# A change to a kernel

A Trainium2 kernel in Tile. Each change is traced through the code before it is run; then its result is given, and at the end why.

## The inputs

From the reference program:

~~~python
D_MODEL = 1024
BATCH = 1
SEQ = 2048
DEPTH = 1
CTX_LEN = 256
GRID_W = 64
D_CONV = D_MODEL
CONV_K = 3
D_LSTM = D_MODEL
N_HEADS = 8
HEAD_DIM = D_LSTM // N_HEADS
CHUNK = 64
EPS = 1e-6
F_BIAS_LO = 3.0
F_BIAS_HI = 6.0
STATE_COLS = 3 * D_LSTM + 4 * N_HEADS
N_IN = STATE_COLS + 2 * D_LSTM + 4 * D_CONV + 2 * D_MODEL
kernel_name = "hybrid_conv_mlstm_prefix_block"
_drawn_inputs = setup_inputs
def setup_inputs(seed: int = 0) -> dict:
    key = jax.random.key(seed)
    ks = jax.random.split(key, 17)
    nrm = lambda k, shape, s: jax.random.normal(k, shape, jnp.float32) * s
    b_in = nrm(ks[8], (DEPTH, N_IN), 0.02)
    f_bias = jnp.linspace(F_BIAS_LO, F_BIAS_HI, N_HEADS, dtype=jnp.float32)
    og = 3 * D_LSTM
    b_in = b_in.at[:, og + N_HEADS:og + 2 * N_HEADS].add(f_bias)
    b_in = b_in.at[:, og + 3 * N_HEADS:og + 4 * N_HEADS].add(f_bias)
    return {
        "x": nrm(ks[0], (BATCH, SEQ, D_MODEL), 1.0),
        "c": nrm(ks[1], (BATCH, D_MODEL), 1.0),
        "ctx": nrm(ks[2], (BATCH, CTX_LEN, D_MODEL), 1.0),
        "c_ctx": nrm(ks[3], (D_MODEL,), 1.0),
        "w_ada": nrm(ks[4], (DEPTH, D_MODEL, 3 * D_MODEL), 0.5 * D_MODEL ** -0.5),
        "b_ada": nrm(ks[5], (DEPTH, 3 * D_MODEL), 0.02),
        "g_norm": 1.0 + nrm(ks[6], (DEPTH, D_MODEL), 0.02),
        "w_in": nrm(ks[7], (DEPTH, D_MODEL, N_IN), D_MODEL ** -0.5),
        "b_in": b_in,
        "w_conv": nrm(ks[9], (DEPTH, CONV_K, D_CONV), CONV_K ** -0.5),
        "b_conv": nrm(ks[10], (DEPTH, D_CONV), 0.02),
        "g_head": 1.0 + nrm(ks[11], (DEPTH, D_LSTM), 0.02),
        "w_pa": nrm(ks[12], (DEPTH, D_CONV, D_MODEL), D_CONV ** -0.5),
        "w_pb": nrm(ks[13], (DEPTH, D_LSTM, D_MODEL), D_LSTM ** -0.5),
        "w_out": nrm(ks[14], (DEPTH, D_MODEL, D_MODEL), D_MODEL ** -0.5),
        "b_out": nrm(ks[15], (DEPTH, D_MODEL), 0.02),
        "g_final": 1.0 + nrm(ks[16], (D_MODEL,), 0.02),
    }
def setup_inputs(seed=0):
    import zlib
    import numpy as np
    out = dict(_drawn_inputs(seed))
    spreads = {}
    factors = {'ctx': 55.024,
     'c_ctx': 63.592,
     'b_ada': 3.985,
     'g_norm': 8.0,
     'b_conv': 200.0,
     'g_head': 200.0,
     'b_out': 200.0,
     'g_final': 21.858,
     'w_pb': 5.897}
    for name, (base, spread) in spreads.items():
        noise = np.random.default_rng([zlib.crc32(name.encode()), seed]).standard_normal(out[name].shape)
        drawn = base * np.exp(spread * noise) if base else spread * noise
        out[name] = __import__('jax').numpy.asarray(drawn.astype(out[name].dtype))
    for name, factor in factors.items():
        out[name] = (out[name] * factor).astype(out[name].dtype)
    return out
~~~

## The kernel

This version passes the check below. Parts that the changes do not touch are left out, as marked.

~~~python
from contextlib import ExitStack
import concourse.bass as bass
import concourse.tile as tile
from concourse import mybir
from concourse.masks import make_identity
from concourse._compat import with_exitstack
F32 = mybir.dt.float32
FR = mybir.dt.float32r
BF = mybir.dt.bfloat16
AF = mybir.ActivationFunctionType
OP = mybir.AluOpType
PSUM = bass.MemoryType.PSUM
DRAM = bass.MemoryType.DRAM
P = 128
D = 1024
NK = 8
L = 2048
T = 1024
NC = T // P
LC = 256
NH = 8
# ... lines 22 to 24 left out
C_Q, C_K, C_V, C_G = 0, 1024, 2048, 3072
C_O, C_ZB, C_BA, C_CA, C_XA, C_ZA, C_GA, C_GB = [3104 + 1024 * i for i in range(8)]
class _Part:
    def __init__(self, owner, part):
        self.owner, self.part = owner, part
# ... lines 30 to 32 left out
def hybrid_kernel(ctx: ExitStack, tc, x, c, ctxt, c_ctx, w_ada, b_ada, g_norm, w_in, b_in,
# ... lines 34 to 36 left out
    ctxt = ctxt[0]
    w_ada = w_ada[0]
    w_in = w_in[0]
    w_pa, w_pb, w_out = w_pa[0], w_pb[0], w_out[0]
    out = out[0]
    cp = ctx.enter_context(tc.tile_pool(name="cp", bufs=1))
    rp = ctx.enter_context(tc.tile_pool(name="rp", bufs=1))
    wp = ctx.enter_context(tc.tile_pool(name="wp", bufs=2))
    tp = ctx.enter_context(tc.tile_pool(name="tp", bufs=2))
    pd = ctx.enter_context(tc.tile_pool(name="pd", bufs=3, space=PSUM))
    pm = ctx.enter_context(tc.tile_pool(name="pm", bufs=1, space=PSUM))
    dp = ctx.enter_context(tc.tile_pool(name="dp", bufs=1, space=DRAM))
    ctx.enter_context(tc.manual_schedule(engines={mybir.EngineType.PE}))
    W2 = (512, 512)
    S2 = [slice(0, 512), slice(512, 1024)]
    uid = [0]
    def nm(s):
        uid[0] += 1
        return f"{s}_{uid[0]}"
    def reg(r, i, shape, dt=F32):
        return rp.tile(shape, dt, tag=f"r{r}_{i}", name=nm(f"r{r}_{i}"))
    def r3():
        return rp.tile([P, 8, T], F32, tag="big", name=nm("big"))
    def t2k(shape=None, dt=F32):
        return tp.tile(shape or [P, 512], dt, tag="t2k", name=nm("t2k"), bufs=3)
    def dense_ps():
        return pd.tile([P, 512], F32, tag="pd", name=nm("pd"))
    def small_ps(shape=None):
        return pm.tile(shape or [P, 512], F32, tag="pa", name=nm("pa"), bufs=2)
    ld = nc.sync
    def drain(g):
        for _ in g:
            pass
    def gap(n):
        for _ in range(n):
            yield
    def chain(*gs):
        for g in gs:
            yield from g
    def inter(bg, fg, ratio):
        acc = 0.0
        for _ in fg:
            acc += ratio
            while acc >= 1.0:
                acc -= 1.0
                next(bg, None)
    def mix(bg, fg, ratio):
        inter(bg, fg, ratio)
        drain(bg)
    bi = b_in[0]
    vec0 = tp.tile([16, P], F32, tag="hf", name="vec0", bufs=1)
    for r0, src in ((0, c[0]), (8, c_ctx)):
        ld.dma_start(vec0[r0:r0 + 8, :], src.rearrange("(r q) -> r q", q=P))
    ident = cp.tile([P, P], F32, name="ident")
# ... lines 91 to 93 left out
    zero = cp.tile([P, 16], F32, name="zero")
# ... lines 95 to 108 left out
    for r0, n, src in [(88, 8, g_norm[0]), (0, 24, bi[0:3072]), (24, 64, bi[3104:11296])]:
        nc.gpsimd.dma_start(vec1[r0:r0 + n, :], src.rearrange("(r q) -> r q", q=P))
    vec2 = t2k([P, P])
# ... lines 112 to 114 left out
    for r0, n, src in rows2:
        nc.gpsimd.dma_start(vec2[r0:r0 + n, :], src.rearrange("(r q) -> r q", q=P))
    gbias = cp.tile([P, 32], F32, name="gbias")
    nc.gpsimd.dma_start(gbias, bass.AP(tensor=bi.tensor, offset=bi.offset + C_G, ap=[[0, P], [1, 32]]))
    pv = small_ps()
    nc.tensor.transpose(pv[:, 0:16], vec0, ident[0:16, 0:16])
    sc_t = cp.tile([P, 16], F32, name="sc_t")
    sc = cp.tile([P, 16], F32, name="sc")
    nc.scalar.activation(sc_t, pv[:, 0:16], AF.Tanh, scale=0.5)
    nc.vector.scalar_tensor_tensor(sc, sc_t, 1.0, pv[:, 0:16], op0=OP.add, op1=OP.mult)
    nc.vector.tensor_scalar(sc, sc, 0.5, None, op0=OP.mult)
# ... lines 126 to 152 stand in the diff
            cols1 = cp.tile([P, 96], F32, name="cols1")
            nc.vector.tensor_copy(cols1, pv[:, 0:96])
# ... lines 155 to 168 stand in the diff
    nc.vector.tensor_tensor(gsc, gsc, b_(cols1[:, 88:96]), op=OP.mult)
    nc.vector.tensor_tensor(shift, adac[:, 0:8, 0:2], b_(cols2[:, 0:8]), op=OP.add)
    hcols = cp.tile([P, 88], F32, name="hcols")
    nc.vector.tensor_scalar(hcols, cols1[:, 0:88], 0.5, None, op0=OP.mult)
    qcols = cp.tile([P, 8], F32, name="qcols")
    nc.vector.tensor_scalar(qcols, cols1[:, 0:8], QS, None, op0=OP.mult)
    ghq = cp.tile([P, 8], F32, name="ghq")
    nc.vector.tensor_scalar(ghq, cols2[:, 56:64], 0.25, None, op0=OP.mult)
    def bcol(col):
        j = col // P if col < C_G else 24 + (col - C_O) // P
        return cols1[:, j:j + 1]
    def hcol(col):
        j = col // P if col < C_G else 24 + (col - C_O) // P
        return hcols[:, j:j + 1]
    hxd = dp.tile([NK, P, T], F32, name="hxd")
    hxsd = dp.tile([2, NK, P, T], F32, name="hxsd")
    def rstd(dst, ss, n):
# ... lines 186 to 225 stand in the diff
        cols = [(j, n, sum(widths[:j])) for j, n in enumerate(widths)]
        for grp in ([cols] if by_k else [[c_] for c_ in cols]):
            pss = [dense_ps() for _ in grp]
            for k in range(NK):
                for pi, (ww, xx) in enumerate(((wh, xh), (wh, xl), (wl, xh))):
# ... lines 231 to 245 stand in the diff
            nc.vector.tensor_copy(gw[:, :, 64 + 16 * b:80 + 16 * b], zero[:, None, :].to_broadcast([P, NK, 16]))
        split(gw[:, :, 0:32], gw[:, :, 32:64], g32)
        return gw
    def gates(key, gw, xs, widths, nch):
        n = 8 * nch
        pg = small_ps()
        o = 0
        for w in widths:
            ps = dense_ps()
            for k in range(NK):
# ... lines 256 to 270 stand in the diff
        fg = tp.tile([P, 2, 8, nch], F32, tag="gtmp", name=nm("fg"), bufs=3)
        for d in range(2):
            for t, dst in ((0, ig), (1, fg)):
                b0 = d * 16 + t * 8
                nc.vector.tensor_tensor(dst[:, d], pgv[:, d, t], gbias[:, b0:b0 + 8, None].to_broadcast([P, 8, nch]),
                                        op=OP.add)
        e = tp.tile([P, 2, 8, nch], F32, tag="gtmp", name=nm("e"), bufs=3)
        fl, el = [t.rearrange("p d h c -> p (d h c)") for t in (fg, e)]
        nc.vector.scalar_tensor_tensor(el, fl, -1.0, fl, op0=OP.mult, op1=OP.max)
# ... lines 280 to 286 stand in the diff
            pb = small_ps()
            nc.tensor.matmul(pb[:, 0:n], tri[d], fgf, start=True, stop=True)
            nc.tensor.matmul(pb[:, n:2 * n], ones, fgf, start=True, stop=True)
            bb = tp.tile([P, 2, n], F32, tag="bb", name=nm("bb"), bufs=3)
            nc.scalar.copy(bb.rearrange("p a n -> p (a n)"), pb[:, 0:2 * n])
# ... lines 292 to 298 stand in the diff
            nc.tensor.transpose(pt[0:n, 0:P], res[d]["a"], ident)
            ar = tp.tile([64, P], F32, tag="ar", name=nm("ar"), bufs=1)
            nc.scalar.copy(ar[0:n, :], pt[0:n, 0:P])
            cm = tp.tile([64, P], F32, tag="cm", name=nm("cm"), bufs=3)
            if d == 0:
                nc.vector.tensor_tensor_scan(cm[0:n, :], ar[0:n, :], ar[0:n, :], -BIG, op0=OP.max, op1=OP.max)
            else:
# ... lines 306 to 312 stand in the diff
            pt = small_ps()
            nc.tensor.transpose(pt[:, 0:n], am.to_broadcast([n, P]), ident[0:n, 0:n])
            amb = tp.tile([P, n], F32, tag="amb", name=nm("amb"), bufs=3)
            nc.scalar.copy(amb, pt[:, 0:n])
            res[d].update(cm=cm, amb=amb)
        gt[key] = res
        yield
    mcarry = []
    for d in range(2):
        t = cp.tile([P, 8], F32, name=f"mcarry{d}")
        nc.vector.memset(t, 0.0)
        mcarry.append(t)
    def gate_finish(key, d, half):
# ... lines 326 to 328 left out
        ml = tp.tile([P, 8, nch], F32, tag="gtmp", name=nm("ml"), bufs=3)
# ... lines 330 to 333 left out
        for i, ch in enumerate(order):
            nxt = mp[:, :, order[i + 1]] if i + 1 < nch else mcarry[d]
            nc.vector.tensor_tensor(ml[:, :, ch], mp[:, :, ch], amb[:, :, ch], op=OP.max)
            nc.vector.tensor_tensor(nxt, ml[:, :, ch], bl[:, :, ch], op=OP.add)
        mpf = mp.rearrange("p h c -> p (h c)")
        mlf = ml.rearrange("p h c -> p (h c)")
        dec = cp.tile([P, n], F32, name=nm("dec"))
        nc.vector.tensor_tensor(dec, mpf, mlf, op=OP.subtract)
        nc.scalar.activation(dec, dec, AF.Exp)
        wk = cp.tile([P, n], F32, name=nm("wk"))
        nc.vector.tensor_tensor(wk, g["a"], mlf, op=OP.subtract)
        nc.scalar.activation(wk, wk, AF.Exp)
# ... lines 346 to 352 stand in the diff
        nc.vector.tensor_copy(mpc, pt[0:n, 0:1])
        mr = g["cm"]
        nc.vector.tensor_scalar(mr, g["cm"], mpc, None, op0=OP.max)
        wr = tp.tile([64, P], F32, tag="ar", name=nm("wr"), bufs=1)
# ... lines 357 to 363 stand in the diff
        nc.vector.tensor_tensor(em, pt[:, 0:n], g["bb"][:, 0, :], op=OP.add)
        nc.scalar.activation(em, em, AF.Exp, scale=-1.0)
        g["em"] = em
        yield
    ktd = dp.tile([NH, P, T], F32, name="ktd")
    ktokd = dp.tile([NH, P, NC, P], F32, name="ktokd")
    vtokd = dp.tile([NH, P, NC, 129], F32, name="vtokd")
    cbd = dp.tile([NH, P, NC, 129], F32, name="cbd")
    std = [dp.tile([NH, P, 129], F32, name=f"std{d}") for d in range(2)]
    def tok_tiles(src, dst, c0, m):
        pt = small_ps()
        for i in range(m):
            nc.tensor.transpose(pt[:, i * P:(i + 1) * P], src[:, (c0 + i) * P:(c0 + i + 1) * P], ident)
            yield
        nc.scalar.copy(dst[:, c0:c0 + m, 0:P], pt[:, 0:m * P].rearrange("p (c d) -> p c d", d=P))
    def update(new, old, ktok, vtok, wk, dec, tag="pu"):
        vw = tp.tile([P, 129], F32, tag="vw", name=nm("vw"))
        nc.gpsimd.tensor_scalar(vw, vtok, wk, None, op0=OP.mult)
        pu = pm.tile([P, 129], F32, tag=tag, name=nm(tag), bufs=1 if tag == "pu" else 2)
        nc.tensor.matmul(pu, ktok, vw, start=True, stop=True)
        if old is None:
            nc.vector.tensor_copy(new, pu)
        else:
            nc.vector.scalar_tensor_tensor(new, old, dec, pu, op0=OP.mult, op1=OP.add)
    def cstate():
        return tp.tile([P, 129], F32, tag="cst", name=nm("cst"), bufs=3)
    def bwd_step(g, h, ch, ktok, vtok, cb, new=None, tag="pu"):
        j = h * NC + ch
        update(cb[:, ch - 1, :] if new is None else new, cb[:, ch, :], ktok[:, ch, :], vtok[:, ch, :],
               g["wk"][:, j:j + 1], g["dec"][:, j:j + 1], tag)
    def to_sb(dst, col, eng=None):
        def evac(j, ps, s):
            nc.scalar.activation(dst[:, s], ps, AF.Identity, bias=bcol(col))
        return evac
# ... lines 398 to 404 stand in the diff
            res.append(t)
        res.append(cx)
    def b1_scan(h, R, res):
        kT, vT, cx = res
        tkc = reg(R, 14, [P, 2, 2, 129])
        ktc, vtc = tkc[:, 0, :, 0:P], tkc[:, 1]
        ktok = reg(R, 7 + h % 2, [P, NC, P])
        vtok = reg(R, 9 + h % 2, [P, NC, 129])
        cb = reg(R, 11, [P, NC, 129])
        nc.gpsimd.memset(vtc[:, :, P:P + 1], 1.0)
        nc.gpsimd.memset(vtok[:, :, P:P + 1], 1.0)
        yield from tok_tiles(cx[:, 0, :], ktc, 0, 2)
        yield from tok_tiles(cx[:, 1, :], vtc, 0, 2)
        def ctx_scan(d):
            g = gt["C"][d]
            order = (0, 1) if d == 0 else (1, 0)
            mid = cstate()
            j = h * 2 + order[0]
            update(mid, None, ktc[:, order[0], :], vtc[:, order[0], :], g["wk"][:, j:j + 1], None, "pn")
            yield
            fin = cstate() if d == 0 else cb[:, NC - 1, :]
            j = h * 2 + order[1]
            update(fin, mid, ktc[:, order[1], :], vtc[:, order[1], :], g["wk"][:, j:j + 1], g["dec"][:, j:j + 1], "pn")
            yield
# ... lines 429 to 436 stand in the diff
        for ch in range(7, 3, -1):
            bwd_step(g, h, ch, ktok, vtok, cb, None, "pn")
            yield
            next(rest)
            yield
# ... lines 442 to 448 stand in the diff
            yield
        fin = cstate()
        bwd_step(g, h, 0, ktok, vtok, cb, fin, "pn")
        yield
        ld.dma_start(std[1][h], fin)
        ld.dma_start(ktd[h], kT)
        ld.dma_start(ktokd[h], ktok)
        ld.dma_start(vtokd[h], vtok)
        ld.dma_start(cbd[h], cb)
    def head_dense(h, half, R, hx, res):
        p2 = h % 2
        kT = reg(R, 2 + p2, [P, T])
        vT = None
        if half == 0:
            yield from proj(w_in, C_K + h * P, hx, to_sb(kT, C_K + h * P))
            vT = reg(R, 6, [P, T])
            yield from proj(w_in, C_V + h * P, hx, to_sb(vT, C_V + h * P))
        else:
            ld.dma_start(kT, ktd[h])
        qT = reg(R, 0 + p2, [P, T])
        def evac_q(j, ps, s):
            nc.scalar.activation(qT[:, s], ps, AF.Identity, bias=qcols[:, h:h + 1], scale=QS)
        yield from proj(w_in, C_Q + h * P, hx, evac_q)
        G = reg(R, 4 + p2, [P, T])
        co, cz = C_O + h * P, C_ZB + h * P
        def evac_o(j, ps, s):
# ... lines 475 to 489 left out
    def scan(h, half, R, hd, y, ms):
        qT, kT, vT, G = hd
        g = gt["AB"[half]]
        ktok = reg(R, 7 + h % 2, [P, NC, P])
        vtok = reg(R, 9 + h % 2, [P, NC, 129])
# ... lines 495 to 497 left out
        if half == 0:
# ... lines 499 to 511 left out
            drain(rest)
# ... lines 513 to 520 left out
        def load_mw(i):
            mw = mws[i] = reg(R, 13 + i % 2, [P, 2, 2, 2 * P])
            src = mwd[half]
# ... lines 524 to 530 left out
        def start(ch):
            j = h * NC + ch
            cc = ch % 2
# ... lines 534 to 542 left out
            pt = ms[0][:, 1, cc]
# ... lines 544 to 565 left out
        for ch in range(NC):
# ... lines 567 to 576 left out
            pt, qw = sp.pop(ch)
            pn = pm.tile([P, 2, 129], F32, tag="pn", name=nm("pn"), bufs=2)
            for d in range(2):
                nc.tensor.matmul(pn[:, d, :], pt[:, d, :], vtok[:, ch, :], start=True, stop=False)
                yield
                st = cf if d == 0 else cb[:, ch, :]
# ... lines 583 to 595 left out
            hf = tp.tile([P, P], F32, tag="hf", name=nm("hf"), bufs=1)
            hbc = ms[1][:, ch % 4, :]
            nc.scalar.activation(hf, pn[:, 0, 0:P], AF.Copy, scale=rd[:, 0:1])
            nc.vector.scalar_tensor_tensor(hbc, pn[:, 1, 0:P], rd[:, 1:2], hf, op0=OP.mult, op1=OP.add)
            nc.scalar.activation(hf, hbc, AF.Square, accum_out=ssq[:, ch:ch + 1])
            rstd(rsq[:, ch:ch + 1], ssq[:, ch:ch + 1], P)
            nc.gpsimd.tensor_scalar(hbc, hbc, rsq[:, ch:ch + 1], None, op0=OP.mult)
            if ch == 3:
                pend.append(finish(0))
        pend.append(finish(4))
        if half == 0:
            ld.dma_start(std[0][h], cf)
    mad = dp.tile([NK, P, T], F32, name="mad")
    sgd = dp.tile([NK, P, T], F32, name="sgd")
    def conv_slab(n, R, hx, cv, ya):
# ... lines 611 to 617 stand in the diff
                                 scale=cols2[:, 40 + n:41 + n])
            u3 = u[:, s].rearrange("p (r i) -> p r i", i=64)
            v3 = v[:, s].rearrange("p (r i) -> p r i", i=64)
            nc.vector.scalar_tensor_tensor(v3[:, :, 1:64], u3[:, :, 0:63], cols2[:, 32 + n:33 + n], v3[:, :, 1:64],
# ... lines 622 to 628 stand in the diff
            nc.vector.tensor_scalar(z[:, s], ps, bcol(cz), 0.5, op0=OP.add, op1=OP.mult)
            nc.vector.scalar_tensor_tensor(z[:, s], tz, 1.0, z[:, s], op0=OP.add, op1=OP.mult)
            nc.vector.tensor_tensor(v[:, s], v[:, s], z[:, s], op=OP.mult)
        yield from proj(w_in, cz, hx, evac_z)
        yh = reg(R, n, [P, T], FR)
        yl = reg(R, 8 + n, [P, T], FR)
        def evac_b(j, ps, s):
            nc.vector.scalar_tensor_tensor(v[:, s], ps, bcol(cb_), v[:, s], op0=OP.add, op1=OP.mult)
            split(yh[:, s], yl[:, s], v[:, s])
        yield from proj(w_in, cb_, hx, evac_b)
        ya[0].append(yh)
        ya[1].append(yl)
    def sig_slab(col, hx, dst, after=None, by_k=False):
        def evac(j, ps, s):
# ... lines 643 to 648 left out
    def conv_branch(R, hx, cv):
# ... lines 650 to 652 left out
        for n in range(NK):
# ... lines 654 to 656 left out
            def evac(j, ps, s):
# ... lines 658 to 665 left out
    class LoadedHx:
        def __init__(self, R, half):
            self.R, self.half, self.t = R, half, {}
        def tile(self, k, part):
            if k not in self.t:
                self.t[k] = reg(self.R, k, [P, T], FR), reg(self.R, 8 + k, [P, T], FR)
                if self.half == 0:
                    wr = wp.tile([P, T], F32, tag="wr", name=nm("hxr"))
                    ld.dma_start(wr, hxd[k])
                    split(*self.t[k], wr)
                else:
                    for p in range(2):
                        nc.gpsimd.dma_start(self.t[k][p], hxsd[p, k])
            return self.t[k][part]
        def parts(self):
            return tuple(_Part(self, p) for p in range(2))
# ... lines 682 to 696 stand in the diff
            yield
            ba = b_ada[0]
            t = t2k()
            ld.dma_start(t, bass.AP(tensor=ba.tensor, offset=ba.offset + 2048 + j * 512, ap=[[0, P], [1, 512]]))
            nc.vector.tensor_tensor(t, pg, t, op=OP.add)
            ld.dma_start(rowd[0, :, S2[j]], t)
            bo = t2k()
            ld.dma_start(bo, bass.AP(tensor=b_out.tensor, offset=b_out.offset + j * 512, ap=[[0, P], [1, 512]]))
            nc.vector.tensor_tensor(bo, bo, t, op=OP.mult)
            ld.dma_start(rowd[1, :, S2[j]], bo)
            for _ in range(4):
                yield
    def load_wo(R, k, wo):
        wr = wp.tile([P, D], F32, tag="wr", name=nm("wor"))
# ... lines 711 to 714 left out
    def pb_branch(R, yb, mg, wo):
        for n in range(NK):
            if n > 0:
                load_wo(R, n - 1, wo)
            def evac(j, ps, s):
# ... lines 720 to 723 left out
                nc.gpsimd.tensor_tensor(mg[:, n, s], mg[:, n, s], sgt, op=OP.add)
            yield from proj(w_pb, n * P, yb, evac)
        load_wo(R, NK - 1, wo)
    def output(half, R, wo, mg):
        gate_t = reg(R, 5, [P, D])
        gb_t = reg(R, 6, [P, D])
        gf_t = reg(R, 7, [P, D])
        ld.dma_start(gate_t, rowd[0])
        ld.dma_start(gb_t, rowd[1])
        ld.dma_start(gf_t, bass.AP(tensor=g_final.tensor, offset=g_final.offset, ap=[[0, P], [1, D]]))
        xts = {}
        def start(i):
            mh = wp.tile([P, NK, P], FR, tag="wh", name=nm("mh"))
            ml = wp.tile([P, NK, P], FR, tag="wl", name=nm("ml"))
            c = slice(i * P, (i + 1) * P)
            if i < 2:
                split(mh[:, 0:7], ml[:, 0:7], mg[:, 0:7, c])
                split(mh[:, 7:8], ml[:, 7:8], mg[:, 7:8, c])
            else:
                split(mh, ml, mg[:, :, c])
            xt = reg(R, 13 + i % 3, [P, D])
            ld.dma_start(xt, x[half * T + i * P:half * T + (i + 1) * P, :])
            nc.gpsimd.tensor_tensor(xt, xt, gb_t, op=OP.add)
            if i % 2:
                pss = [pm.tile([P, 512], F32, tag="pn", name=nm("po"), bufs=2) for _ in range(2)]
            else:
                pss = [dense_ps() for _ in range(2)]
            xts[i] = mh, ml, xt, pss
        def mm(i, ks, js):
            mh, ml, _, pss = xts[i]
            for k in ks:
                for pi, (a, b) in enumerate(((mh, wo[0]), (mh, wo[1]), (ml, wo[0]))):
                    for j in js:
                        nc.tensor.matmul(pss[j], a[:, k, :], b[k][:, S2[j]],
                                         start=(k == 0 and pi == 0), stop=(k == NK - 1 and pi == 2))
                        yield
        def end(i):
            _, _, xt, pss = xts.pop(i)
            ss = tp.tile([P, 2], F32, tag="ss", name=nm("ss"), bufs=4)
            for j in range(2):
                s = S2[j]
                t = t2k()
                nc.vector.tensor_tensor(t, pss[j], gate_t[:, s], op=OP.mult)
                nc.vector.tensor_tensor(xt[:, s], xt[:, s], t, op=OP.add)
                junk = t2k([P, 512], BF)
                nc.scalar.activation(junk, xt[:, s], AF.Square, accum_out=ss[:, j:j + 1])
            rs = tp.tile([P, 1], F32, tag="rs", name=nm("rs"), bufs=4)
            nc.gpsimd.tensor_tensor(rs, ss[:, 0:1], ss[:, 1:2], op=OP.add)
            rstd(rs, rs, D)
            row = half * T + i * P
            for j in range(2):
# ... lines 775 to 780 stand in the diff
        yield from mm(0, range(7), (0, 1))
        yield from mm(1, range(7), (0, 1))
        for i in range(2):
            yield from mm(i, (7,), (0, 1))
            end(i)
        for i in range(2, NC):
            start(i)
            if i < NC - 1:
                yield from mm(i, A, (0, 1))
            else:
                yield from mm(i, A, (0,))
                yield from mm(i, A, (1,))
            end(i)
# ... lines 794 to 840 stand in the diff
        cv = r3()
        bg = conv_branch(WR, hx, cv)
        if half == 0:
            gw = load_gate_w(WR)
            def early():
                yield from last
                yield from gates("A", gw, hx, W2, NC)
# ... lines 848 to 853 stand in the diff
        y = r3()
        res = []
        drain(head_dense(0, half, WR, hx, res))
        ms = (reg(WR, 15, [P, 2, 2, 2, P]), reg(WR, 12, [P, 8, P]))
        for h in range(NH):
            nxt = []
            if h + 1 < NH:
                bg = head_dense(h + 1, half, WR, hx, nxt)
                mix(bg, scan(h, half, WR, res, y, ms), 3 if half == 0 else 2.5)
            else:
                bg = gb_slabs(hx)
                mix(bg, chain(scan(h, half, WR, res, y, ms), (None for _ in range(8)), run_pend()), 3)
            res = nxt
# ... lines 867 to 871 left out
        mg = r3()
        wo = ([], [])
        drain(pb_branch(HR, yb, mg, wo))
        drain(output(half, WR, wo, mg))
# ... lines 876 to 878 left out
def kernel(**inputs):
# ... lines 880 to 886 left out
    for name in _INS:
        a = _np.ascontiguousarray(inputs[name])
        arrays[f"in_{name}_dram"] = a
        args.append(nc.dram_tensor(f"in_{name}_dram", a.shape, _mybir.dt.from_np(a.dtype),
                                   kind="ExternalInput").ap())
    for i, (shape, dtype) in enumerate(_OUTS):
        dt = _mybir.dt.from_np(_np.dtype(dtype))
        args.append(nc.dram_tensor(f"out_{i}_dram", shape, dt, kind="ExternalOutput").ap())
# ... lines 895 to 898 left out
~~~

## The check

Each version is built for the chip and then run in the instruction-level simulator with its race detector on. The run must end, and the outputs must be finite and agree with the reference within bounds. A version can fail by a data race, a semaphore race, a deadlock, NaN or inf, wrong values, a read of memory that it has not written, or a refusal by the build. The simulator fills memory that was never written with NaN and refuses most reads of bytes that still belong to an earlier tile. Tile gives a tile its slot at its first write; tiles of one tag take their slots in the order in which the code first writes them, while other ready work may be reordered; a deadlock over slots is found when the kernel is built.

## Change 1, to the kernel above

~~~diff
--- before.py
+++ after.py
@@ -126,27 +126,30 @@
     def split(hi, lo, raw):
         nc.scalar.copy(hi, raw)
         nc.vector.tensor_tensor(lo, raw, hi.bitcast(F32), op=OP.subtract)
-    c4 = wp.tile([P, NK, P], FR, tag="wr", name="c4")
-    nc.vector.tensor_copy(c4.rearrange("p k (a b) -> p (k a) b", b=16),
-                          zero[:, None, :].to_broadcast([P, NK * 8, 16]))
     scv = sc.rearrange("p (s k) -> p k s", s=2)
-    split(c4[:, :, 0:2], c4[:, :, 2:4], scv)
+    strip = []
+    for i in range(2):
+        st = reg(0, 12 + i, [P, 4, 140], FR)
+        nc.vector.tensor_copy(st.rearrange("p k (a b) -> p k a b", b=14),
+                              zero[:, None, None, 0:14].to_broadcast([P, 4, 10, 14]))
+        split(st[:, :, 12:14], st[:, :, 14:16], scv[:, 4 * i:4 * i + 4])
+        strip.append(st)
     shift = cp.tile([P, 8, 2], F32, name="shift")
     gsc = cp.tile([P, 8, 2], F32, name="gsc")
-    pss = [dense_ps(), dense_ps()] + [pm.tile([P, 512], F32, tag="pn", name=nm("pada"), bufs=2) for _ in range(2)]
-    pc_ = small_ps()
+    pada = small_ps()
     for q in range(2):
         for k in range(NK):
             i = q * NK + k
             wt = reg(1, i, [P, 1024])
             ld.dma_start(wt, w_ada[k * P:(k + 1) * P, q * 1024:(q + 1) * 1024])
-            wh = reg(0, 2 * (i % 7), [P, 1024], FR)
-            wl = reg(0, 2 * (i % 7) + 1, [P, 1024], FR)
+            wh = reg(0, 2 * (i % 6), [P, 1024], FR)
+            wl = reg(0, 2 * (i % 6) + 1, [P, 1024], FR)
             split(wh, wl, wt)
             for j in range(2):
+                o = 12 - 4 * (2 * q + j)
                 for pi, ww in enumerate((wh, wl)):
-                    nc.tensor.matmul(pss[2 * q + j], c4[:, k, :], ww[:, j * 512:(j + 1) * 512],
-                                     start=(k == 0 and pi == 0), stop=(k == NK - 1 and pi == 1))
+                    nc.tensor.matmul(pada, strip[k // 4][:, k % 4, o:o + P], ww[:, j * 512:(j + 1) * 512],
+                                     start=(i + j + pi == 0), stop=(i == 15 and j + pi == 2))
         if q == 0:
             pv = small_ps()
             nc.tensor.transpose(pv[:, 0:P], vec1, ident)
@@ -155,14 +158,14 @@
             nc.tensor.transpose(pv[:, P:2 * P], vec2, ident)
             cols2 = cp.tile([P, 64], F32, name="cols2")
             nc.vector.tensor_copy(cols2, pv[:, P:P + 64])
-        for j in range(2):
-            row = t2k([P, 512])
-            (nc.scalar.copy if j else nc.vector.tensor_copy)(row[0:4, :], pss[2 * q + j][0:4, :])
-            for r in range(4):
-                i = q * 8 + j * 4 + r
-                nc.tensor.transpose(pc_[:, 4 * i:4 * i + 4], row[0:4, r * P:(r + 1) * P], ident[0:4, 0:4])
+    row = t2k([P, 512])
+    nc.vector.tensor_copy(row[0:16, :], pada[0:16, :])
+    pc_ = small_ps()
+    for r in range(4):
+        nc.tensor.transpose(pc_[:, 16 * r:16 * r + 16], row[0:16, r * P:(r + 1) * P], ident[0:16, 0:16])
     adac = t2k([P, 16, 4])
-    nc.vector.tensor_copy(adac.rearrange("p k s -> p (k s)"), pc_[:, 0:64])
+    nc.vector.tensor_copy(adac.rearrange("p (m r) s -> p m r s", r=4),
+                          pc_[:, 0:64].rearrange("p (r m s) -> p m r s", r=4, m=4))
     nc.vector.tensor_tensor(adac[:, :, 0:2], adac[:, :, 0:2], adac[:, :, 2:4], op=OP.add)
     b_ = lambda ap: ap[:, :, None].to_broadcast([P, 8, 2])
     nc.vector.scalar_tensor_tensor(gsc, adac[:, 8:16, 0:2], 1.0, b_(cols2[:, 8:16]), op0=OP.add, op1=OP.add)
@@ -186,40 +189,64 @@
         w = dst.shape[1]
         nc.gpsimd.tensor_scalar(dst, ss, 1.0 / n, EPS, op0=OP.mult, op1=OP.add)
         nc.gpsimd.tensor_tensor(dst, dst, neghalf[:, 0:w], op=OP.pow)
-    def prep(src, xt, i0, nt, s, dest, spill):
-        for i in range(nt):
-            xi = xt[i0 + i]
-            ld.dma_start(xi, src[(i0 + i) * P:(i0 + i + 1) * P, :])
-            ss = tp.tile([P, 2], F32, tag="ss", name=nm("ss"), bufs=4)
-            for j in range(2):
-                junk = pm.tile([P, 512], F32, tag="pn", name=nm("junk"), bufs=2)
-                nc.scalar.activation(junk, xi[:, S2[j]], AF.Square, accum_out=ss[:, j:j + 1])
-            rs = tp.tile([P, 1], F32, tag="rs", name=nm("rs"), bufs=4)
-            nc.gpsimd.tensor_tensor(rs, ss[:, 0:1], ss[:, 1:2], op=OP.add)
-            rstd(rs, rs, D)
-            nc.vector.tensor_scalar(xi, xi, rs, None, op0=OP.mult)
+    def norm(src, xt, i, eng):
+        xi = xt[i]
+        ld.dma_start(xi, src[i * P:(i + 1) * P, :])
+        rs = tp.tile([P, 1], F32, tag="rs", name=nm("rs"), bufs=4)
+        ss = tp.tile([P, 2], F32, tag="ss", name=nm("ss"), bufs=4)
+        for j in range(2):
+            junk = pm.tile([P, 512], F32, tag="pu", name=nm("junk"))
+            nc.scalar.activation(junk, xi[:, S2[j]], AF.Square, accum_out=ss[:, j:j + 1])
+        nc.gpsimd.tensor_tensor(rs, ss[:, 0:1], ss[:, 1:2], op=OP.add)
+        rstd(rs, rs, D)
+        if eng is nc.scalar:
+            nc.scalar.activation(xi, xi, AF.Copy, scale=rs)
+        else:
+            eng.tensor_scalar(xi, xi, rs, None, op0=OP.mult)
+    def cols(xt, i0, nt, s, dest, spill, bank, lo_eng=None):
         w = nt * P
         for k in range(NK):
-            pt = dense_ps() if dest is not None else small_ps()
+            pt = bank(k)
             for i in range(nt):
                 nc.tensor.transpose(pt[:, i * P:(i + 1) * P], xt[i0 + i][:, k * P:(k + 1) * P], ident)
-                yield
+                if spill is not None:
+                    yield
             val = t2k()
             nc.vector.tensor_scalar(val[:, 0:w], pt[:, 0:w], gsc[:, k, s:s + 1], shift[:, k, s:s + 1],
                                     op0=OP.mult, op1=OP.add)
             if dest is not None:
                 hi, lo = dest(k)
                 nc.scalar.activation(hi, pt[:, 0:w], AF.Identity, bias=shift[:, k, s:s + 1], scale=gsc[:, k, s:s + 1])
-                (nc.gpsimd if k % 2 else nc.vector).tensor_tensor(lo, val[:, 0:w], hi.bitcast(F32), op=OP.subtract)
+                lo_eng(k).tensor_tensor(lo, val[:, 0:w], hi.bitcast(F32), op=OP.subtract)
+                yield
             if spill is not None:
                 ld.dma_start(hxd[k, :, spill:spill + w], val[:, 0:w])
+    SPL = 2
+    PF = 3
+    LT = 4
+    late = []
     def load_slab(src, col):
         wr = wp.tile([P, NK, P], F32, tag="wr", name=nm("wr"))
+        if late:
+            nc.gpsimd.tensor_copy(wr[:, 0, 0:1], late[0])
         ld.dma_start(wr, src.rearrange("(k p) n -> p k n", p=P)[:, :, col:col + P])
         wh = wp.tile([P, NK, P], FR, tag="wh", name=nm("wh"))
         wl = wp.tile([P, NK, P], FR, tag="wl", name=nm("wl"))
-        split(wh, wl, wr)
+        for i in range(SPL):
+            ks = slice(i * NK // SPL, (i + 1) * NK // SPL)
+            split(wh[:, ks], wl[:, ks], wr[:, ks])
         return wh, wl
+    plan, loaded = [], []
+    def prefetch():
+        if plan and plan[0] is not None and not loaded:
+            loaded.append((plan[0], load_slab(*plan.pop(0))))
+    def take(src, col):
+        if plan and plan[0] is None:
+            plan.pop(0)
+        prefetch()
+        (src_, col_), w = loaded.pop(0)
+        assert src_ is src and col_ == col
+        return w
     def dense(w, xs, widths, evac, by_k=False):
         wh, wl = w
         xh, xl = xs
@@ -231,15 +258,39 @@
                     for ps, (j, n, o) in zip(pss, grp):
                         nc.tensor.matmul(ps[:, 0:n], ww[:, k, :], xx[k][:, o:o + n],
                                          start=(k == 0 and pi == 0), stop=(k == NK - 1 and pi == 2))
-                        yield
+                        if n == 512 or (3 * k + pi) % 2:
+                            yield
+                if len(widths) > 1 and k == PF and (by_k or grp[0][0] == 0):
+                    prefetch()
             for ps, (j, n, o) in zip(pss, grp):
                 evac(j, ps[:, 0:n], slice(o, o + n))
     def proj(src, col, xs, evac, by_k=False):
-        yield from dense(load_slab(src, col), xs, W2, evac, by_k)
+        yield from dense(take(src, col), xs, W2, evac, by_k)
+    def proj2(src, cs, xs, evacs):
+        ws = [take(src, col) for col in cs]
+        late.clear()
+        pss = [[dense_ps() for _ in S2], [pm.tile([P, 512], F32, tag="pn", name=nm("pd2"), bufs=2) for _ in S2]]
+        for k0, k1 in ((0, 5), (5, NK)):
+            parts = [[(k, i) for k in range(k0, k1)] for i in range(2)]
+            parts = [[p for ps in zip(*parts) for p in ps]] if k0 == 0 else parts
+            for part in parts:
+                if part[0] == (5, 1):
+                    prefetch()
+                for k, i in part:
+                    for pi, (ww, xx) in enumerate(((ws[i][0], xs[0]), (ws[i][0], xs[1]), (ws[i][1], xs[0]))):
+                        for ps, s in zip(pss[i], S2):
+                            nc.tensor.matmul(ps, ww[:, k, :], xx[k][:, s],
+                                             start=(k == 0 and pi == 0), stop=(k == NK - 1 and pi == 2))
+                            yield
+                if k1 == NK:
+                    i = part[0][1]
+                    for j, s in enumerate(S2):
+                        evacs[i](j, pss[i][j], s)
     gt = {}
+    GAPS = [11, 28, 12, 16, 40, 18]
     mwd = [dp.tile([2, 2, 64, P], F32, name=f"mwd{i}") for i in range(2)]
     def load_gate_w(R):
-        g32 = wp.tile([P, NK, 32], F32, tag="wl", name=nm("g32"))
+        g32 = reg(R, 8, [P, NK, 32])
         ld.dma_start(g32, w_in.rearrange("(k p) n -> p k n", p=P)[:, :, C_G:C_G + 32])
         gw = reg(R, 15, [P, NK, P], FR)
         for b in range(4):
@@ -256,15 +307,13 @@
                 for pi, xx in enumerate(xs):
                     nc.tensor.matmul(ps[:, 0:w], gw[:, k, :], xx[k][:, o:o + w],
                                      start=(k == 0 and pi == 0), stop=(k == NK - 1 and pi == 1))
-                    yield
             g64 = t2k([64, 512])
             nc.scalar.copy(g64[:, 0:w], ps[0:64, 0:w])
-            yield from gap(4)
+            yield from gap(GAPS[0])
             for q in range(w // P):
                 ch = o // P + q
                 nc.tensor.matmul(pg[:, ch * 32:(ch + 1) * 32], g64[:, q * P:(q + 1) * P], sel,
                                  start=True, stop=True)
-                yield
             o += w
         pgv = pg[:, 0:nch * 32].rearrange("p (c d t h) -> p d t h c", d=2, t=2, h=8)
         ig = tp.tile([P, 2, 8, nch], F32, tag="gtmp", name=nm("ig"), bufs=3)
@@ -280,7 +329,7 @@
         nc.scalar.activation(el, el, AF.Exp, scale=-1.0)
         nc.scalar.activation(el, el, AF.Ln, bias=ones[:, 0:1])
         nc.vector.scalar_tensor_tensor(fl, fl, 0.0, el, op0=OP.min, op1=OP.subtract)
-        yield from gap(8)
+        yield from gap(GAPS[1])
         res = []
         for d in range(2):
             fgf = fg[:, d].rearrange("p h c -> p (h c)")
@@ -292,7 +341,7 @@
             a = cp.tile([P, n], F32, name=nm("a"))
             nc.vector.tensor_tensor(a, ig[:, d].rearrange("p h c -> p (h c)"), bb[:, 0, :], op=OP.subtract)
             res.append(dict(bb=bb, a=a, n=n, nch=nch))
-        yield from gap(6)
+        yield from gap(GAPS[2])
         cms = []
         for d in range(2):
             pt = small_ps()
@@ -306,7 +355,7 @@
                 nc.vector.tensor_tensor_scan(cm[0:n, ::-1], ar[0:n, ::-1], ar[0:n, ::-1], -BIG,
                                              op0=OP.max, op1=OP.max)
             cms.append(cm)
-        yield from gap(8)
+        yield from gap(GAPS[3])
         for d in range(2):
             cm = cms[d]
             am = cm[0:n, P - 1:P] if d == 0 else cm[0:n, 0:1]
@@ -346,7 +395,7 @@
         g.update(dec=dec, wk=wk)
         if half is None:
             return
-        yield from gap(20)
+        yield from gap(GAPS[4])
         pt = small_ps()
         nc.tensor.transpose(pt[0:n, 0:P], mpf, ident)
         mpc = tp.tile([64, 1], F32, tag="mpc", name=nm("mpc"))
@@ -357,7 +406,7 @@
         nc.scalar.activation(wr, mr, AF.Exp, bias=mpc, scale=-1.0)
         ld.dma_start(mwd[half][0, d], mr)
         ld.dma_start(mwd[half][1, d], wr)
-        yield from gap(6)
+        yield from gap(GAPS[5])
         pt = small_ps()
         nc.tensor.transpose(pt[:, 0:n], mr, ident[0:n, 0:n])
         em = cp.tile([P, n], F32, name=nm("em"))
@@ -398,7 +447,7 @@
     def b1_dense(h, R, hx, hc, res):
         cx = reg(R, 12 + h % 2, [P, 2, LC])
         for i, (col, tag) in enumerate(((C_K + h * P, 2 + h % 2), (C_V + h * P, 6))):
-            w = load_slab(w_in, col)
+            w = take(w_in, col)
             yield from dense(w, hc, (LC,), to_sb(cx[:, i, :], col))
             t = reg(R, tag, [P, T])
             yield from dense(w, hx, W2, to_sb(t, col), h == NH - 1 and i == 1)
@@ -429,8 +478,8 @@
             if d == 0:
                 ld.dma_start(std[0][h], fin)
         yield from tok_tiles(kT, ktok, 4, 4)
+        yield from tok_tiles(vT, vtok, 4, 4)
         yield from ctx_scan(1)
-        yield from tok_tiles(vT, vtok, 4, 4)
         yield from ctx_scan(0)
         g = gt["B"][1]
         rest = chain(tok_tiles(kT, ktok, 0, 4), tok_tiles(vT, vtok, 0, 4))
@@ -442,7 +491,7 @@
             next(rest)
             yield
         drain(rest)
-        yield
+        yield from gap(4)
         for ch in range(3, 0, -1):
             bwd_step(g, h, ch, ktok, vtok, cb, None, "pn")
             yield
@@ -611,7 +660,6 @@
         b3 = 3 * (n % 2)
         u, v, z = cv[:, b3, :], cv[:, b3 + 1, :], cv[:, b3 + 2, :]
         cx, cc, cb_, cz = [q + n * P for q in (C_XA, C_CA, C_BA, C_ZA)]
-        yield from proj(w_in, cx, hx, to_sb(u, cx), n == 0)
         def evac_c(j, ps, s):
             nc.vector.scalar_tensor_tensor(u[:, s], ps, bcol(cc), u[:, s], op0=OP.add, op1=OP.mult)
             nc.scalar.activation(v[:, s], u[:, s], AF.Identity, bias=cols2[:, 24 + n:25 + n],
@@ -622,7 +670,11 @@
                                            op0=OP.mult, op1=OP.add)
             nc.vector.scalar_tensor_tensor(v3[:, :, 0:63], u3[:, :, 1:64], cols2[:, 48 + n:49 + n], v3[:, :, 0:63],
                                            op0=OP.mult, op1=OP.add)
-        yield from proj(w_in, cc, hx, evac_c)
+        if n == 0:
+            yield from proj2(w_in, (cx, cc), hx, (to_sb(u, cx), evac_c))
+        else:
+            yield from proj(w_in, cx, hx, to_sb(u, cx))
+            yield from proj(w_in, cc, hx, evac_c)
         def evac_z(j, ps, s):
             tz = t2k()
             nc.scalar.activation(tz, ps, AF.Tanh, bias=hcol(cz), scale=0.5)
@@ -682,15 +734,17 @@
     rowd = dp.tile([2, P, D], F32, name="rowd")
     def late_rows(R):
         acc = reg(R, 15, [P, D])
+        agr = r3()
         for k in range(NK):
-            wr = wp.tile([P, D], F32, tag="wr", name=nm("agr"))
-            ld.dma_start(wr, w_ada[k * P:(k + 1) * P, 2048:3072])
+            ld.dma_start(agr[:, k, :], w_ada[k * P:(k + 1) * P, 2048:3072])
+        yield from gap(8)
+        for k in range(NK):
+            wr = agr[:, k, :]
+            yield from gap(3)
             if k == 0:
                 nc.vector.tensor_scalar(acc, wr, sc[:, k:k + 1], None, op0=OP.mult)
             else:
                 nc.vector.scalar_tensor_tensor(acc, wr, sc[:, k:k + 1], acc, op0=OP.mult, op1=OP.add)
-            for _ in range(4):
-                yield
         for j in range(2):
             pg = small_ps()
             nc.tensor.matmul(pg, ones, acc[:, S2[j]], start=True, stop=True)
@@ -775,6 +829,8 @@
                 s = S2[j]
                 nc.vector.scalar_tensor_tensor(xt[:, s], xt[:, s], rs, gf_t[:, s], op0=OP.mult, op1=OP.mult)
                 ld.dma_start(out[row:row + P, s], xt[:, s])
+            if i == LT:
+                late.append(rs)
         A = range(NK)
         start(0)
         start(1)
@@ -794,47 +850,101 @@
     xc = [reg(0, 14 + i, [P, D]) for i in range(2)]
     hcc = [reg(1, i, [P, 4, LC], FR) for i in (0, 1, 4, 5)]
     hc = ([hcc[k // 4][:, k % 4, :] for k in range(NK)], [hcc[2 + k // 4][:, k % 4, :] for k in range(NK)])
-    drain(prep(ctxt, xc, 0, 2, 1, lambda k: (hc[0][k], hc[1][k]), None))
+    xB = r3()
+    xB = [xB[:, i, :] for i in range(8)]
+    hx = ([], [])
+    for i in range(2):
+        norm(ctxt, xc, i, (nc.vector, nc.scalar)[i])
+    for h in range(1, NH):
+        plan.extend((w_in, c_ + h * P) for c_ in (C_K, C_V))
+    for half in range(2):
+        plan.append(None)
+        for n in range(NK):
+            plan.extend((w_in, c_ + n * P) for c_ in (C_XA, C_CA, C_ZA, C_BA))
+        for n in range(NK):
+            plan.extend(((w_in, C_GA + n * P), (w_pa, n * P)))
+        for h in range(NH):
+            plan.extend((w_in, c_ + h * P) for c_ in ((C_K, C_V) if half == 0 else ()) + (C_Q, C_O, C_ZB))
+        plan.extend((w_in, C_GB + n * P) for n in range(NK))
+        plan.extend((w_pb, n * P) for n in range(NK))
+    slabs = [load_slab(w_in, C_K)]
+    for i in range(2):
+        norm(x[T:2 * T, :], xB, i, nc.vector)
+    slabs.append(load_slab(w_in, C_V))
+    for i in range(2, 8):
+        norm(x[T:2 * T, :], xB, i, nc.vector)
     gw = load_gate_w(1)
-    hx = ([], [])
     for k in range(NK):
         hx[0].append(reg(0, k, [P, T], FR))
         hx[1].append(reg(0, 8 + k, [P, T], FR))
-    xB = r3()
-    xB = [xB[:, i, :] for i in range(8)]
-    def prepB(gi):
-        s = S2[gi]
-        return prep(x[T:2 * T, :], xB, gi * 4, 4, 0, lambda k: (hx[0][k][:, s], hx[1][k][:, s]), None)
-    drain(prepB(0))
+    def bank(k):
+        return small_ps() if k % 2 else pm.tile([P, 512], F32, tag="pn", name=nm("pt"), bufs=2)
+    def lo_eng(k):
+        return nc.gpsimd if k % 2 else nc.vector
+    def first(res):
+        cx = reg(1, 12, [P, 2, LC])
+        dst = [reg(1, 2, [P, T]), reg(1, 10, [P, T])]
+        prep = [cols(xc, 0, 2, 1, lambda k: (hc[0][k], hc[1][k]), None, bank, lo_eng)]
+        for j in range(2):
+            prep.append(cols(xB, 4 * j, 4, 0, lambda k, s=S2[j]: (hx[0][k][:, s], hx[1][k][:, s]), None, bank, lo_eng))
+        prep = chain(*prep)
+        for _ in range(2):
+            next(prep)
+        for t, (xs, o, n) in enumerate(((hc, 0, LC), (hx, 0, 512), (hx, 512, 512))):
+            pss = [dense_ps() for _ in range(2)]
+            for k in range(NK):
+                next(prep, None)
+                if t == 2 and k == 5:
+                    prefetch()
+                for ps, (wh, wl) in zip(pss, slabs):
+                    for pi, (ww, xx) in enumerate(((wh, xs[0]), (wh, xs[1]), (wl, xs[0]))):
+                        nc.tensor.matmul(ps[:, 0:n], ww[:, k, :], xx[k][:, o:o + n],
+                                         start=(k == 0 and pi == 0), stop=(k == NK - 1 and pi == 2))
+                        yield
+            for i, col in enumerate((C_K, C_V)):
+                if t == 0:
+                    to_sb(cx[:, i, :], col)(0, pss[i][:, 0:n], slice(0, n))
+                else:
+                    to_sb(dst[i], col)(0, pss[i], slice(o, o + n))
+        res.extend(dst + [cx])
     res = []
-    bg = b1_dense(0, 1, hx, hc, res)
-    inter(bg, prepB(1), 0.7)
-    inter(bg, gates("C", gw, hc, (LC,), 2), 0.7)
+    bg = chain(first(res), (None for _ in range(1)))
+    for _ in range(48 * 2):
+        next(bg)
+    inter(bg, gates("C", gw, hc, (LC,), 2), 1)
     for d in range(2):
         drain(gate_finish("C", d, None))
-    inter(bg, gates("B", gw, hx, W2, NC), 0.8)
+    drain(bg)
+    kv = [res] + [[] for _ in range(NH - 1)]
+    done = [0]
+    def b1_all():
+        for h in range(1, NH):
+            for _ in b1_dense(h, 1, hx, hc, kv[h]):
+                yield
+            done[0] = h
+    bg = b1_all()
+    inter(bg, gates("B", gw, hx, W2, NC), 1)
     inter(bg, gate_finish("B", 1, 1), 1)
     for k in range(NK):
         for p in range(2):
             ld.dma_start(hxsd[p, k], hx[p][k].bitcast(F32))
-    drain(bg)
     def prepA():
         xA = r3()
         xA = [xA[:, i, :] for i in range(8)]
         for gi in range(2):
-            yield from prep(x[0:T, :], xA, gi * 4, 4, 0, None, gi * 512)
+            for i in range(4):
+                norm(x[0:T, :], xA, gi * 4 + i, nc.vector)
+            yield from cols(xA, gi * 4, 4, 0, None, gi * 512, lambda k: small_ps())
     extra = chain(prepA(), late_rows(1))
-    for h in range(NH):
-        nxt = []
-        if h + 1 < NH:
-            fg = b1_scan(h, 1, res)
-            if h >= 1:
-                fg = chain(fg, (next(extra, None) for _ in range(18)))
-            mix(b1_dense(h + 1, 1, hx, hc, nxt), fg, 2.6)
-        else:
-            drain(extra)
-            last = b1_scan(h, 1, res)
-        res = nxt
+    for h in range(NH - 1):
+        fg = b1_scan(h, 1, kv[h])
+        if h >= 1:
+            fg = chain(fg, (next(extra, None) for _ in range(20)))
+        inter(bg, fg, 1.9)
+        while done[0] <= h:
+            next(bg, None)
+    drain(extra)
+    last = b1_scan(NH - 1, 1, kv[NH - 1])
     for half in range(2):
         HR, WR = (0, 1) if half == 0 else (1, 0)
         hx = LoadedHx(HR, half).parts()
@@ -848,6 +958,8 @@
                 yield from gate_finish("A", 0, 0)
                 yield from gate_finish("A", 1, 0)
                 yield from gate_finish("B", 0, 1)
+            for _ in range(96):
+                next(bg)
             mix(bg, early(), 2)
         else:
             drain(bg)
~~~

### Trace

1. Hunks in order.
- Ada: `c4` becomes `strip` (r0_12, r0_13, [P,4,140] FR). One accumulator `pada` (tag pa) replaces four. Weight slots become `i % 6`, and the copy into `adac` is new.
- `prep` becomes `norm` (junk on tag pu, now 512 wide) and `cols` (banks pn/pa). New: `late`, `plan`, `prefetch`, `take`, and a split slab load.
- `dense` yields and prefetches. New `proj2` (pd ×2, pn ×2).
- `g32` moves to r1_8.
- `GAPS` are added and yields are removed in `gates`.
- `b1_dense` uses `take`. `b1_scan` is reordered.
- `conv_slab` n=0 uses `proj2`.
- `late_rows` loads into `r3()` (tag big).
- `late.append(rs)`.
- Main: `first`, `dst` on r1_2 and r1_10, `b1_all`, 96 trips ahead.

2. Strip. 140 = 10×14, so the zero copy covers the whole tile. Columns 12:16 receive hi and lo. o = 12, 8, 4, 0, and o+128 ≤ 140. For m = 2q+j the window places the data at output partitions 12−o = 4m..4m+3 and zeros elsewhere. All 64 matmuls add into `pada`, with `start` only at i=j=pi=0. That first matmul covers 128 partitions × 512 columns, so the later ones accumulate properly. Weight slots are r0_0..11, clear of 12 and 13.

3. `adac`. `pc_` column 16r+4m+s maps to adac index 4m+r, which is w_ada column 512m+128r. The original index was q*8+j*4+r, the same value. Tag pa has 2 slots: `pada`, then `pv` at q=0, then `pc_` in the slot `pv` frees after the `cols2` copy. No cycle arises.

4. PSUM count: pd 3, pa 2, pn 2, pu 1 = 8 banks. pu at 512 fp32 is one bank. SBUF: r tags are already [P,1024] fp32, so there is no growth.

5. `norm`. `rs` is written by GpSimd after both accumulations, and the scale follows on VectorE or ScalarE. An `AF.Copy` with a pointer scale is the form of `activation(hf, ..., AF.Copy, scale=rd[:, 0:1])`. Every byte of `xi` is loaded first.

6. `first`. `cols` with `dest` yields once per k, after `lo` is written, giving 24 yields in the chain. Two are taken up front and one per trip. At t=0, k=0, items hc0..2 exist. At t=1, k=0 the count is 11, covering hx half 0 for k≤2. At t=2, k=7 the count is 26, past all 24. Each matmul's operand precedes it.
Slots: `hx[0][k]` on r0_k waits for the ada `wh`/`wl` readers, which are early PE work. `hx[1][6]`, `hx[1][7]` sit on r0_14 and r0_15, which hold `xc`. The last `xc` transposes are item 8, issued at t=0, k=5, while hx k=6 is item 15. Those slots are free in time.

7. The prefetch in `first` at t=2, k=5. Both wh/wl slots hold `slabs`. The new split needs the slot of K0, freed after the K0 matmuls at k=7 on PE. Do those matmuls need ScalarE work queued behind the split? At t=2, k=5 the count is 2+16+6 = 24, and `next(prep)` comes before `prefetch()`, so all prep is issued earlier. The `pss` slots are already held. That closes it. `proj2` behaves alike: the prefetch sits at part (5,1), after slab 0's matmuls and its evac.

8. Gates C and B against `bg`. The 96 yields cover t=0 and t=1. `hc` is complete. `gates("C")` matmuls now have no yields, so its `dense_ps` group is emitted before the t=2 `pss`. C yields 11+28+12+16+1 = 68, more than the 49 left, so `bg` ends. `dst[0]` on r1_2 and `cx` on r1_12 follow only ada tiles. `g32` on r1_8 is read by `split` long before `ktok` of h=1 takes that tag.

9. Gates B and head 1. Yields for B: 11×2+28+12+16+1 = 79. `gate_finish` gives at least 40+18+1 = 59. The total is about 138 at ratio 1. `b1_dense` yields 12+48 per column, so 120 per head. `bg` therefore finishes head 1 and goes about 18 yields into head 2 before `b1_scan(0)` is traced.

10. Is that a problem? Head 2 takes `cx = reg(R, 12 + 0)`, the tag of head 0's `cx`. After 12 yields `evac` runs `to_sb(cx[:, 0, :])`, the first write of the new r1_12 tile. `rp` has one slot per tag. Head 0's `cx` is read by `tok_tiles(cx[:, 0, :], ktc, 0, 2)` and `cx[:, 1, :]` in `b1_scan(0)`, PE transposes traced later. The evac must wait for them. PE is under `manual_schedule`, so its order is the traced order. Those transposes come after about 6 further head-2 matmuls, plus those interleaved at 1.9 per yield.

11. Do those matmuls need the evac? pd has 3 slots. Head 2 cx-K holds one slot until its evac. `dense(w, hx, W2)` group j=0 takes a second slot for 24 yields, covering yields 133..156. The four `cx` transposes fall at `bg` counts of about 138..146, inside group j=0. The second slot was freed by head 1's V evac, which needs r1_6. Head 0's V is on r1_10, so r1_6 is free. The transposes run, and the evac follows. The copy after the first `tok_tiles` is not required for the release of `cx`. Its pa slots come from gate tiles whose readers are ScalarE/VectorE work that Tile may reorder. No cycle is shown here.

12. `t = reg(R, 2)` for head 2 is first written at `bg` count about 156, and needs head 0's `kT` released: all its transposes, plus `dma_start(ktd[h], kT)`. `b1_scan(0)` yields: 4+8+4 = 16, then about 12–16 in the first loop, then 4 gaps, 3 and 1, about 38 in all. The kT transposes 0..3 come in `rest`, at yields about 17–24, or `bg` about 170–184. Groups: j=0 (slot B) ends at 156, and j=1 (slot C) ends at 180. cx-V (slot A, freed) runs 180–192. V j=0 at 192 needs slot A, released after the cx-V evac, or slot B, which needs the K evac, which needs `kT` released. The transposes are before 192. The `ktd` DMA depends only on `kT`, and SP is not in the manual set, so it may go when ready. V's evac on r1_6 then needs head 1's `vT` read by `b1_scan(1)`. `b1_scan(0)` ends at about 138+72 = 210, and `done[0]` = 1 lets `b1_scan(1)` start there. V j=0 ends at 216 (slot B) and j=1 at 240 (slot C).

13. Scan 1 starts at 210. Its cx transposes come by 218, `vT` 4..7 at yields 9–12, and `vT` 0..3 at about yields 24–31, or `bg` 256–270. Head 3 cx-K takes slot A at 240–252, and its evac is free. K j=0 at 252 needs a slot: B and C are stuck, but A is released after its evac. If slots come from a free pool, A serves 252–276, and the `vT` transposes land before 276. The margin is small. With `fg` at about 38+20 yields ×1.9 = 110 < 120, the lead shrinks by 10 per head. Lines 440–442 show two `next(rest)` per trip, so the loop has 3 yields per trip, 12 in all. The last `vT` transpose is then by yield 28, at `bg` about 263. That is before 276.

14. `late`. `rs` of i=4 is read once at half 1's first load. `take` loads cx with `late` set and cc too, then `late.clear()` runs. `rs` has 4 slots, and i=5..7 use the other three. The one-element GpSimd write precedes the DMA, and Tile orders the two writes. `agr` waits for `xA`'s release, and `cv` waits for `agr`.

15. Forecast. The values are consistent. The chief risk is the slot pressure of steps 12–13, which stays acyclic by narrow margins and closes on the early `rest` transposes in `b1_scan`. A deadlock is the possible failure. A pass is more likely.

Verdict before the run: it passes the check (chance of passing: 60 in 100).

### Result

The version deadlocked.

~~~text
DeadlockException: Deadlock detected!
Tile mh_2265_13346 (needed by I-13348, InstTensorCopy from kernel.py::127) is waiting for a slot of tag 'wh' of pool 'wp' (bufs=2); all of that tag's slots are held by mh_2260_13335, wh_2249_13270.
Tile r1_13_2295_13571 (needed by I-13572, InstDMACopy from kernel.py::799) is waiting for a slot of tag 'r1_13' of pool 'rp' (bufs=1); all of that tag's slots are held by r1_13_2262_13341.
Tile r1_14_2306_13647 (needed by I-13648, InstDMACopy from kernel.py::799) is waiting for a slot of tag 'r1_14' of pool 'rp' (bufs=1); all of that tag's slots are held by r1_14_2267_13352.
Tile r1_15_2317_13723 (needed by I-13724, InstDMACopy from kernel.py::799) is waiting for a slot of tag 'r1_15' of pool 'rp' (bufs=1); all of that tag's slots are held by r1_15_2284_13495.
Tile r1_5_2366_14041 (needed by I-14043, InstDMACopy from kernel.py::730) is waiting for a slot of tag 'r1_5' of pool 'rp' (bufs=1); all of that tag's slots are held by r1_5_2257_13329.
Tile r1_6_2368_14051 (needed by I-14053, InstDMACopy from kernel.py::730) is waiting for a slot of tag 'r1_6' of pool 'rp' (bufs=1); all of that tag's slots are held by r1_6_2258_13330.
Tile r1_7_2370_14061 (needed by I-14063, InstDMACopy from kernel.py::730) is waiting for a slot of tag 'r1_7' of pool 'rp' (bufs=1); all of that tag's slots are held by r1_7_2259_13331.
If the tiles on a line above must be live at the same time, raise bufs= for their tag or give some of them another tag.
  line 1007, in kernel: with _tile.TileContext(nc) as tc:
~~~

## Trying a fix

In the message's first line, `mh_2265`, the `mh` of `start(1)`, needs a `wh` slot; `mh_2260` of `start(0)` and slab `wh_2249` hold both. The names between `wh_2249` and `gate_t` (2257) likely place that slab at the `prefetch()` in the last `w_pb` projection of half 0. There `take` finds that projection's slab in `loaded` and `None` at `plan[0]`, and pops `None`. `loaded` then empties, and `dense` at `k == PF` prefetches half 1's first slab. Its matmuls follow `output` on PE; `mh_2260` waits for `mm(0, (7,))`, behind `mm(1, range(7))`, which needs `mh_2265`. The other lines follow. The change's `take` set it off. `None` must last until `loaded` is empty; guarding its pop also mends the same slip at the last `C_V` slab.

~~~diff
--- before.py
+++ after.py
@@ -242,5 +242,5 @@
             loaded.append((plan[0], load_slab(*plan.pop(0))))
     def take(src, col):
-        if plan and plan[0] is None:
+        if not loaded and plan and plan[0] is None:
             plan.pop(0)
         prefetch()
~~~

The last `w_pb` projection now leaves `None` in place, so `output` starts with no future slab in `wh` or `wl`. Half 1's `take` for `C_XA` finds `loaded` empty, drops `None` and loads after `output`, with `late` set. Half 0 begins likewise, after the last `C_V` slab; `proj2` still takes two slabs with two slots. No tile is added. The build stopped before simulation, so a race or wrong value elsewhere may still be hidden. Chance of passing: 77 in 100.

The patched version passed the check.

The pass confirms that `None`, kept until `loaded` is empty, breaks the slot cycle; the patched version was not run on a chip. It cures the fault and keeps every prefetch within a phase. It gives up the loads of the first `C_XA` slabs ahead of each half, an overlap that the barrier was there to prevent. The mend at the last `C_V` slab was not tested alone.

## Why change 1 failed

A prefetched slab holds its slot of a shared tag until its last reader. When those readers come after another phase in the fixed PE order, that phase has one slot fewer, and `output` needs both for its first two tiles. The rule comes from the code and the message. Before the change, `proj` called `load_slab` at the point of use, so half 1's first slab came after every `mh` of half 0.

On a chip. The build stops while the instructions are being ordered, so no program exists and nothing reaches a chip.

The trace in hindsight. No step ran `take` and `prefetch` across a `None`, and none counted the holders of tag `wh` in `output`. Step 7 checked only the prefetches in `first` and `proj2`.

Step 14 is false for the failing version: "`take` loads cx with `late` set and cc too". It assumed that the barrier held until half 1. There cx is loaded while `late` is still empty, and only cc sees it. So `rs` is read at half 1's second slab load and not, as the same step says, "at half 1's first load". In the patched version the quoted words hold, and both loads read `rs`.

Step 12 counts 3 yields in the last loop of `b1_scan`. The `yield` printed after lines 442 to 448 is a second one per trip, so that loop has 6 and the scan has 16+12+4+6+1 = 39. The total of "about 38" stays near, and step 13's 110 becomes (39+20) × 1.9, about 112. The slot pressure of steps 12–13, in which step 15 sees the chief risk, is not what the message reports. The patch leaves those lines as they were, and the build got through them.

To carry over. When a change adds a prefetch into a shared tag, run the queue logic by hand at each barrier entry to see which tile is loaded early. Then count the tiles of that tag live in the next phase against `bufs`, in the fixed PE order.
